# Reordered weight-split and norm-accumulation work on VectorE and ScalarE in the mixer's paired output-projection loop

A Trainium2 kernel in raw Bass, reviewed for correctness before it was run.

## The reference

~~~python
import jax, jax.numpy as jnp
from jax import lax
import numpy as np
D_MODEL = 1024
BATCH = 1
SEQ = 512
DEPTH = 1
HEAD_DIM = 64
N_HEADS_SB = 8
N_HEADS_FOX = 8
D_SB = N_HEADS_SB * HEAD_DIM
D_FOX = N_HEADS_FOX * HEAD_DIM
D_MIX = D_SB + D_FOX
D_IN = 3 * D_SB + 3 * D_FOX + N_HEADS_FOX
D_FF = 2816
D_PLE = 256
BLOCK_Q = 128
EPS = 1e-6
FFN_RES_WEIGHT = 0.5
FORGET_BIAS_INIT = 3.0
kernel_name = "hybrid_stickbreak_fox_macaron_block"
def rms_norm(x, g):
    xf = x.astype(jnp.float32)
    y = xf * lax.rsqrt(jnp.mean(xf * xf, axis=-1, keepdims=True) + EPS)
    return (y * g.astype(jnp.float32)).astype(x.dtype)
def swiglu(h, w_gate, w_up, w_down):
    return (jax.nn.silu(h @ w_gate) * (h @ w_up)) @ w_down
def split_heads(t, n_heads):
    b, s, _ = t.shape
    return t.reshape(b, s, n_heads, HEAD_DIM).transpose(0, 2, 1, 3)
def merge_heads(t):
    b, h, s, d = t.shape
    return t.transpose(0, 2, 1, 3).reshape(b, s, h * d)
def stick_breaking_block(q_blk, k_pre, v_pre, q_start):
    n_q = q_blk.shape[2]
    n_k = k_pre.shape[2]
    z = jnp.einsum('bhqd,bhkd->bhqk', q_blk.astype(jnp.float32), k_pre.astype(jnp.float32)) * (HEAD_DIM ** -0.5)
    t_idx = q_start + jnp.arange(n_q)[:, None]
    s_idx = jnp.arange(n_k)[None, :]
    causal = s_idx < t_idx
    log_1m_beta = jnp.where(causal, jax.nn.log_sigmoid(-z), 0.0)
    tail = lax.cumsum(log_1m_beta, axis=3, reverse=True) - log_1m_beta
    a = jnp.where(causal, jnp.exp(jax.nn.log_sigmoid(z) + tail), 0.0)
    return jnp.einsum('bhqk,bhkd->bhqd', a, v_pre.astype(jnp.float32))
def forgetting_block(q_blk, k_pre, v_pre, fcum_q, fcum_k, q_start):
    n_q = q_blk.shape[2]
    n_k = k_pre.shape[2]
    logits = jnp.einsum('bhqd,bhkd->bhqk', q_blk.astype(jnp.float32), k_pre.astype(jnp.float32)) * (HEAD_DIM ** -0.5)
    logits = logits + fcum_q[..., :, None] - fcum_k[..., None, :]
    t_idx = q_start + jnp.arange(n_q)[:, None]
    s_idx = jnp.arange(n_k)[None, :]
    logits = jnp.where(s_idx <= t_idx, logits, -jnp.inf)
    w = jax.nn.softmax(logits, axis=-1)
    return jnp.einsum('bhqk,bhkd->bhqd', w, v_pre.astype(jnp.float32))
def token_mixer(h, w_in, b_forget, sb_group_g, fox_group_g, w_out):
    b, s, _ = h.shape
    proj = h @ w_in
    o = np.cumsum([0, D_SB, D_SB, D_SB, D_FOX, D_FOX, D_FOX, N_HEADS_FOX])
    q_sb = split_heads(proj[..., o[0]:o[1]], N_HEADS_SB)
    k_sb = split_heads(proj[..., o[1]:o[2]], N_HEADS_SB)
    v_sb = split_heads(proj[..., o[2]:o[3]], N_HEADS_SB)
    q_fx = split_heads(proj[..., o[3]:o[4]], N_HEADS_FOX)
    k_fx = split_heads(proj[..., o[4]:o[5]], N_HEADS_FOX)
    v_fx = split_heads(proj[..., o[5]:o[6]], N_HEADS_FOX)
    f_logit = proj[..., o[6]:o[7]].astype(jnp.float32) + b_forget.astype(jnp.float32)
    fcum = lax.cumsum(jax.nn.log_sigmoid(f_logit), axis=1).transpose(0, 2, 1)
    outs_sb, outs_fx = [], []
    for i in range(s // BLOCK_Q):
        s0 = i * BLOCK_Q
        s1 = s0 + BLOCK_Q
        outs_sb.append(stick_breaking_block(q_sb[:, :, s0:s1], k_sb[:, :, :s1], v_sb[:, :, :s1], s0))
        outs_fx.append(forgetting_block(q_fx[:, :, s0:s1], k_fx[:, :, :s1], v_fx[:, :, :s1],
                                        fcum[:, :, s0:s1], fcum[:, :, :s1], s0))
    o_sb = merge_heads(jnp.concatenate(outs_sb, axis=2))
    o_fx = merge_heads(jnp.concatenate(outs_fx, axis=2))
    merged = jnp.concatenate([rms_norm(o_sb, sb_group_g), rms_norm(o_fx, fox_group_g)], axis=-1)
    return merged.astype(h.dtype) @ w_out
def setup_inputs(seed: int = 0) -> dict:
    key = jax.random.key(seed)
    ks = iter(jax.random.split(key, 32))
    def dense(shape, fan_in):
        return jax.random.normal(next(ks), (DEPTH,) + shape, jnp.float32) * (fan_in ** -0.5)
    def gain(dim):
        return 1.0 + 0.02 * jax.random.normal(next(ks), (DEPTH, dim), jnp.float32)
    inp = {}
    inp["x"] = jax.random.normal(next(ks), (BATCH, SEQ, D_MODEL), jnp.float32)
    inp["p"] = jax.random.normal(next(ks), (DEPTH, BATCH, SEQ, D_PLE), jnp.float32)
    inp["ffn1_pre_g"] = gain(D_MODEL)
    inp["ffn1_w_gate"] = dense((D_MODEL, D_FF), D_MODEL)
    inp["ffn1_w_up"] = dense((D_MODEL, D_FF), D_MODEL)
    inp["ffn1_w_down"] = dense((D_FF, D_MODEL), D_FF)
    inp["ffn1_post_g"] = gain(D_MODEL)
    inp["mix_pre_g"] = gain(D_MODEL)
    inp["w_in"] = dense((D_MODEL, D_IN), D_MODEL)
    inp["b_forget"] = FORGET_BIAS_INIT + 0.5 * jax.random.normal(next(ks), (DEPTH, N_HEADS_FOX), jnp.float32)
    inp["sb_group_g"] = gain(D_SB)
    inp["fox_group_g"] = gain(D_FOX)
    inp["w_out"] = dense((D_MIX, D_MODEL), D_MIX)
    inp["mix_post_g"] = gain(D_MODEL)
    inp["ffn2_pre_g"] = gain(D_MODEL)
    inp["ffn2_w_gate"] = dense((D_MODEL, D_FF), D_MODEL)
    inp["ffn2_w_up"] = dense((D_MODEL, D_FF), D_MODEL)
    inp["ffn2_w_down"] = dense((D_FF, D_MODEL), D_FF)
    inp["ffn2_post_g"] = gain(D_MODEL)
    inp["ple_pre_g"] = gain(D_MODEL)
    inp["w_ple_gate"] = dense((D_MODEL, D_MODEL), D_MODEL)
    inp["w_ple_proj"] = dense((D_PLE, D_MODEL), D_PLE)
    inp["ple_post_g"] = gain(D_MODEL)
    return inp
def reference(x, p, ffn1_pre_g, ffn1_w_gate, ffn1_w_up, ffn1_w_down, ffn1_post_g,
              mix_pre_g, w_in, b_forget, sb_group_g, fox_group_g, w_out, mix_post_g,
              ffn2_pre_g, ffn2_w_gate, ffn2_w_up, ffn2_w_down, ffn2_post_g,
              ple_pre_g, w_ple_gate, w_ple_proj, ple_post_g):
    for i in range(DEPTH):
        f1 = swiglu(rms_norm(x, ffn1_pre_g[i]), ffn1_w_gate[i], ffn1_w_up[i], ffn1_w_down[i])
        x = x + FFN_RES_WEIGHT * rms_norm(f1, ffn1_post_g[i])
        m = token_mixer(rms_norm(x, mix_pre_g[i]), w_in[i], b_forget[i],
                        sb_group_g[i], fox_group_g[i], w_out[i])
        x = x + rms_norm(m, mix_post_g[i])
        f2 = swiglu(rms_norm(x, ffn2_pre_g[i]), ffn2_w_gate[i], ffn2_w_up[i], ffn2_w_down[i])
        x = x + FFN_RES_WEIGHT * rms_norm(f2, ffn2_post_g[i])
        gate = jax.nn.sigmoid(rms_norm(x, ple_pre_g[i]) @ w_ple_gate[i])
        e = gate * (p[i] @ w_ple_proj[i])
        x = x + rms_norm(e, ple_post_g[i])
    return x
_drawn_inputs = setup_inputs
def setup_inputs(seed=0):
    import zlib
    import numpy as np
    out = dict(_drawn_inputs(seed))
    spreads = {}
    factors = {'ffn1_pre_g': 3.938,
     'ffn1_post_g': 5.565,
     'mix_pre_g': 3.333,
     'sb_group_g': 23.919,
     'fox_group_g': 24.442,
     'mix_post_g': 12.32,
     'ffn2_pre_g': 24.019,
     'ffn2_post_g': 37.685,
     'ple_pre_g': 33.9,
     'ple_post_g': 24.111}
    for name, (base, spread) in spreads.items():
        noise = np.random.default_rng([zlib.crc32(name.encode()), seed]).standard_normal(out[name].shape)
        drawn = base * np.exp(spread * noise) if base else spread * noise
        out[name] = __import__('jax').numpy.asarray(drawn.astype(out[name].dtype))
    for name, factor in factors.items():
        out[name] = (out[name] * factor).astype(out[name].dtype)
    return out
~~~

## The kernel before

This version passed the check below.

Parts that the change does not touch are left out, as marked.

~~~python
import concourse.bass as bass
from concourse import mybir
from contextlib import ExitStack
P = 128
SEQ = 512
D = 1024
DC = D // P
FF = 2816
FC = FF // P
HEADS = 8
HD = 64
TILES = HEADS // 2
D_PLE = 256
TB = SEQ // P
EPS = 1e-6
MASKED = -1e30
GAINS = [("ffn1_pre_g", 8), ("ffn1_post_g", 8), ("mix_pre_g", 8), ("sb_group_g", 4), ("fox_group_g", 4),
         ("mix_post_g", 8), ("ffn2_pre_g", 8), ("ffn2_post_g", 8), ("ple_pre_g", 8)]
GAIN_AT = {}
GAIN_ROWS = 0
for _name, _rows in GAINS:
    GAIN_AT[_name] = GAIN_ROWS
    GAIN_ROWS += _rows
SLOTS = 4
STEP_UNITS = 8
STEPS = FC // 2
UP_UNITS = STEPS * STEP_UNITS
DOWN_UNITS = 2 * FC
TILE_UNITS = 12
PARTS = DC
PAIR_UNITS = 3
OUT_UNITS = PARTS + PAIR_UNITS * (DC // 2)
EARLY = 6
FIRST_AHEAD = [(), (), (), (), (0,), (1,), (2, 3), (4, 5)]
TAIL_STEPS = 2
BODY_STEPS = STEPS - TAIL_STEPS
TAIL_UNITS = 4 * TAIL_STEPS
PLE_UNITS = 20
U_UP = [0, UP_UNITS + DOWN_UNITS + TILES * TILE_UNITS + OUT_UNITS]
U_DOWN = [u + UP_UNITS for u in U_UP]
U_MIX = U_DOWN[0] + DOWN_UNITS
U_OUT = U_MIX + TILES * TILE_UNITS
U_PAIR = U_OUT + PARTS
UNITS = U_DOWN[1] + DOWN_UNITS
MIX_PAIRS = [(0, 1), (2, 5), (3, 4)]
MIX_FIRST = [(0, 0), (0, 1), (1, 0), (1, 1), (0, 2), (1, 2), (2, 0), (2, 1), (3, 0), (2, 2), (3, 2), (3, 1)]
MIX_BANK = [5, 6, 7, 0, 1, 4]
Z_AT = {0: (0, 0, 512), 1: (1, 0, 384), 3: (1, 384, 128), 2: (2, 0, 256)}
Z_BANKS = [[0], [1, 3], [2]]
Z_W = [512, 512, 256]
Z_COLS = sum(Z_W)
PART_BANKS = [[(4, 7), (4,), (1,)], [(7,), (4, 0), (1,)]]
PART_AT = [[(0, 1), (2,), (3,)], [(4,), (5, 6), (7,)]]
L_AT = {3: (0, 0, 512), 2: (1, 0, 384), 0: (1, 384, 128), 1: (2, 0, 256)}
PROJ_BANK = [5, 6, 7, 4] * 2
GATE_BANK = [4, 5, 6, 7] * 2
XT_BANK = [1, 2, 3, 0] * 2
LAST_COLS = [slice(0, 256), slice(256, 512)]
LAST_BANK = 4
N_FFN1_PRE, N_FFN1_POST, N_MIX_PRE, N_SB, N_FOX, N_MIX_POST, N_FFN2_PRE, N_FFN2_POST, N_PLE_PRE = range(9)
SQ_AT = [0, 8, 16, 24, 28, 32, 40, 48, 56, 64]
def build(nc, t, out):
    f32, f32r = mybir.dt.float32, mybir.dt.float32r
    ALU, ACT, AX = mybir.AluOpType, mybir.ActivationFunctionType, mybir.AxisListType.X
    MUL, ADD, SUB, MAX, MIN = ALU.mult, ALU.add, ALU.subtract, ALU.max, ALU.min
    def ds(start, size):
        return bass.ds(start, size)
    with ExitStack() as ctx:
        def sb(name, shape, dt=f32):
            return ctx.enter_context(nc.sbuf_tensor(name, shape, dt))
        def sem(name):
            return ctx.enter_context(nc.semaphore(name))
# ... lines 73 to 93 left out
        H = [big[:, 0:FC, :], big[:, FC:2 * FC, :]]
# ... lines 95 to 128 left out
        bank = [ctx.enter_context(nc.psum_tensor(f"bank{i}", [P, SEQ], f32)) for i in range(8)]
        Z, O_BANK, G_BANK, L_BANKS, T_BANK = bank[0:3], bank[3], bank[4], [bank[5], bank[6]], bank[7]
# ... lines 131 to 156 left out
        part_hi, part_lo = sem("part_hi"), sem("part_lo")
        fox_done, y_half, y_out = sem("fox_done"), sem("y_half"), sem("y_out")
        p_t, p_copied, p_hi, p_lo = sem("p_t"), sem("p_copied"), sem("p_hi"), sem("p_lo")
        ple_loaded = [sem(f"ple_loaded{i}") for i in range(2)]
# ... lines 161 to 170 left out
        def _(sp):
# ... lines 172 to 289 left out
            for i in range(DC // 2):
                u = U_PAIR + PAIR_UNITS * i
                c = slice(2 * P * i, 2 * P * (i + 1))
                load_unit(u, u % SLOTS, w_out[:, TILES - 1:TILES, c], 1, 2 * P)
# ... lines 294 to 312 left out
        def _(pool):
# ... lines 314 to 335 left out
            def add_squares(n, chunks=DC):
# ... lines 337 to 340 left out
                for k in range(chunks):
                    at = SQ_AT[n] + k
                    pool.wait_ge(squared, at + 1)
                    if at:
# ... lines 345 to 361 left out
        CONSTS = 9
# ... lines 363 to 369 left out
        def _(act):
# ... lines 371 to 380 left out
            def ahead(base, i, stride, j):
# ... lines 382 to 386 left out
                else:
                    split_hi(16 * ((base + j) // SLOTS + 2) + i * (4 * stride), slot, after=base + j + 1 + stride * i)
            def squares(at, src, rows=slice(0, P), par=0):
                if not isinstance(at, int) or at >= 2:
                    act.wait_ge(added, at - 1)
                act.activation(sq[rows, par, :], src, ACT.Square).then_inc(squared, 1)
            def factor(n, slot, s_bank, count):
                act.wait_ge(summed, n + 1)
# ... lines 395 to 397 left out
            def prep(stage, n, gain, used, between=None):
# ... lines 399 to 401 left out
                for k in range(DC):
                    act.wait_ge(x_ready, DC * stage + k + 1)
                    act.activation(xg[:, 0, k, :], xT[:, k, :], ACT.Copy, scale=gains[:, g + k:g + k + 1]).then_inc(xg_hi, 1)
                    squares(SQ_AT[n] + k, xT[:, k, :], par=k % 2)
                    if between:
                        between(k)
# ... lines 408 to 434 left out
            def down(f):
# ... lines 436 to 458 left out
                for m in range(4):
                    if m == 3:
                        act.wait_ge(w_used, base + 4)
                    else:
                        act.wait_ge(y_done, 6 * f + m + 1)
                    squares(SQ_AT[n] + m, bank[m + 4][:, :], par=m % 2)
                for j in range(4, 7):
                    ahead(base, 0, 4, j)
# ... lines 467 to 469 left out
                for m in range(4, 8):
                    if m == 7:
                        act.wait_ge(w_used, base + 8)
                    else:
                        act.wait_ge(y_done, 6 * f + m)
                    squares(SQ_AT[n] + m, bank[m - 4][:, :], par=m % 2)
                ahead(base, 0, 4, 7)
                factor(n, 0, bank[4], D)
# ... lines 478 to 515 left out
            def mixer_tile(j, more):
                for hh in range(2):
# ... lines 518 to 526 left out
                    for b in range(3):
                        e = el[:, 512 * b:512 * b + Z_W[b]]
                        act.wait_ge(z_done, 3 * hd + b + 1)
                        act.activation(e, Z[b][:, 0:Z_W[b]], ACT.Abs).then_inc(absz, 1)
                        act.wait_ge(absz, 3 * hd + b + 1)
                        act.activation(e, e, ACT.Exp, scale=-1.0).then_inc(exp_z, 1)
                        act.wait_ge(exp_z, 3 * hd + b + 1)
                        act.activation(e, e, ACT.Ln, bias=1.0).then_inc(lnz, 1)
                    for b in range(3):
                        c = slice(512 * b, 512 * b + Z_W[b])
                        act.wait_ge(sp_full, 3 * hd + b + 1)
                        act.activation(sp_r[0][:, c], spf[:, c], ACT.Copy).then_inc(sp_hi, 1)
                    if hh == 0:
                        v_split(j, 1)
                    def softmax_exp(i, b):
                        lb, at, w = L_AT[b]
                        src = L_BANKS[lb % 2][:, at:at + w]
                        first = 512 * lb + at
                        act.wait_ge(neg_max, 4 * hd + (1, 3, 3, 4)[i])
                        act.activation(pr[:, first:first + w], src, ACT.Exp, bias=stat[:, 0, b:b + 1],
                                       accum_out=stat[:, 1, b:b + 1]).then_inc(p_exp, 1)
                    for i, b in enumerate((3, 2, 0)):
                        softmax_exp(i, b)
                    unit(0)
                    unit(1)
                    act.wait_ge(tri_done, hd + 1)
                    for b in range(3):
                        c = slice(512 * b, 512 * b + Z_W[b])
                        act.activation(el[:, c], Z[b][:, 0:Z_W[b]], ACT.Exp).then_inc(a_exp, 1)
                        act.wait_ge(a_exp, 3 * hd + b + 2)
                        act.activation(sp_r[0][:, c], el[:, c], ACT.Copy).then_inc(a_hi, 1)
                    softmax_exp(3, 1)
                    unit(2)
                    unit(3)
                    if hh == 1 and more:
                        qk_split(j + 1, 0)
                    def out_copy(kind):
                        act.wait_ge(o_done, 2 * hd + kind + 2)
                        act.activation(o_sum[halves[hh], kind, :], O_BANK[halves[0], :], ACT.Copy).then_inc(o_half, 1)
                    def out_hi(kind, gain):
                        if hh == 0:
                            return
                        act.wait_ge(o_added, 2 * hd + kind + 2)
                        g = gains[:, ds(GAIN_AT[gain] + j, 1)]
                        act.activation(oT[0][:, ds(j + 4 * kind, 1), :], o_sum[:, kind, :].unsqueeze(1), ACT.Copy,
                                       scale=g).then_inc(o_hi, 1)
                        act.wait_ge(added, SQ_AT[N_SB] + 2 * j + kind)
                        act.activation(o_sq, o_sum[:, kind, :], ACT.Square).then_inc(squared, 1)
                    out_copy(0)
                    for b in range(3):
                        c = slice(512 * b, 512 * b + Z_W[b])
                        act.wait_ge(pt_done, 3 * hd + b + 1)
                        act.activation(pt_r[0][:, c], (T_BANK, L_BANKS[1], L_BANKS[0])[b][:, 0:Z_W[b]],
                                       ACT.Copy).then_inc(pt_hi, 1)
                    out_hi(0, "sb_group_g")
                    unit(4)
                    if hh == 1 and more:
                        v_split(j + 1, 0)
                    unit(5)
                    if hh == 1 and more:
                        qk_split(j + 1, 1)
                    out_copy(1)
                    out_hi(1, "fox_group_g")
            act.wait_ge(consts, CONSTS)
            act.activation(const_r[:, :, :], const_in, ACT.Copy).then_inc(const_hi, 1)
            act.wait_ge(gains_ready, 1)
            def early(base, stride):
                def between(k):
                    if k >= 2:
                        ahead(base, 0, stride, k - 2)
                return between
            def first_units(k):
                if k < SLOTS:
                    split_hi(k, k)
                for j in FIRST_AHEAD[k]:
                    ahead(U_UP[0], 0, STEP_UNITS, j)
            prep(0, N_FFN1_PRE, "ffn1_pre_g", None, first_units)
            up(0, bank[7])
            down(0)
            prep(1, N_MIX_PRE, "mix_pre_g", U_DOWN[0], early(U_MIX, TILE_UNITS))
            mixer_start()
            act.sem_inc(a_exp, 1)
            with act.Fori(0, TILES - 1) as j:
                mixer_tile(j, True)
            mixer_tile(TILES - 1, False)
            for i in range(DC // 2):
                base = U_PAIR + PAIR_UNITS * i
                ahead(base, 0, 0, 0)
                ahead(base, 0, 0, 1)
                if i == 0:
                    factor(N_SB, 0, bank[6], D // 2)
                    factor(N_FOX, 1, bank[7], D // 2)
                for a in range(2):
                    act.wait_ge(y_out, 2 * i + a + 1)
                    squares(SQ_AT[N_MIX_POST] + 2 * i + a, y_sb[:, 2 * i + a, :], par=a)
                ahead(base, 0, 0, 2)
            factor(N_MIX_POST, 0, bank[0], D)
            prep(2, N_FFN2_PRE, "ffn2_pre_g", U_UP[1], early(U_UP[1], STEP_UNITS))
            up(1, bank[7])
            down(1)
            def e_copy(r):
                act.wait_ge(e_done, r + 1)
                half, b = divmod(r, TB)
                act.activation(e_tok[TB * half + b], bank[PROJ_BANK[r]][:, :], ACT.Copy).then_inc(e_copied, 1)
            def e_copies(k):
                for r in (2 * k + 1, 2 * k + 2):
                    if r < 2 * TB:
                        e_copy(r)
                if k == 5:
                    act.wait_ge(e_done, 2 * TB)
            act.wait_ge(w_lo, UNITS)
            e_copy(0)
            prep(3, N_PLE_PRE, "ple_pre_g", None, e_copies)
            act.wait_ge(summed, N_PLE_PRE + 1)
            act.activation(cols[:, 0, :], bank[0][:, 0:TB], ACT.Ln, bias=eps_col[:, :], scale=1.0 / D).then_inc(pre_ln, 1)
            act.wait_ge(pre_ln, 1)
            act.activation(cols[:, 0, :], cols[:, 0, :], ACT.Exp, scale=-0.5).then_inc(pre_ready, 1)
            act.wait_ge(pre_ready, 1)
            act.wait_ge(x_ready, 4 * DC)
            act.wait_ge(ple_lo, PLE_UNITS)
            act.wait_ge(added, SQ_AT[N_PLE_PRE + 1])
            for b in range(TB):
                last = b == TB - 1
                def sigmoid(r, c=slice(0, SEQ), done=0):
                    act.wait_ge(gate_done, r + 1 + done)
                    if r >= 4:
                        act.wait_ge(out_stored[r % 4], 16)
                    act.activation(sig[r % 4][:, c], gate_bank(r, c)[:, c], ACT.Sigmoid,
                                   scale=cols[:, 0, b:b + 1]).then_inc(sig_done, 1)
                def square(r):
                    half = r % 2
                    act.wait_ge(e_out, r + 1)
                    if r >= 2:
                        act.wait_ge(e_squared, r - 1)
                    act.activation(sq[:, half, :], e_tok[TB * half + b], ACT.Square,
                                   accum_out=cols[:, 1 + half, b:b + 1]).then_inc(e_squared, 1)
                sigmoid(2 * b)
                if last:
                    square(2 * b)
                    for i, c in enumerate(LAST_COLS):
                        sigmoid(2 * b + 1, c, i)
                else:
                    sigmoid(2 * b + 1)
                act.preload_act_table_set("natural_log_exp_and_others")
                if not last:
                    square(2 * b)
                    square(2 * b + 1)
                act.wait_ge(post_sum, b + 1)
                act.activation(cols[:, 3, b:b + 1], cols[:, 3, b:b + 1], ACT.Ln, bias=eps_col[:, :], scale=1.0 / D).then_inc(post_ln, 1)
                act.wait_ge(post_ln, b + 1)
                act.activation(cols[:, 3, b:b + 1], cols[:, 3, b:b + 1], ACT.Exp, scale=-0.5).then_inc(post_ready, 1)
        @block.vector
        def _(dve):
            def lo_of(at, slot):
                dve.wait_ge(w_hi, at)
                dve.tensor_tensor(w_slot(1, slot, 0, 4 * P), w_raw[:, slot, :], plain(w_slot(0, slot, 0, 4 * P)),
                                  SUB).then_inc(w_lo, 1)
            def ahead(base, i, stride, j):
                if isinstance(i, int) and base + stride * i + j + SLOTS >= UNITS:
                    return
                slot = (base + j + (stride * i if isinstance(i, int) else 0)) % SLOTS
                lo_of(base + j + SLOTS + 1 + stride * i, slot)
            def zero_acc(n, slot):
                if n:
                    dve.wait_ge(summed, n)
                dve.memset(acc[:, slot, :], 0.0).then_inc(acc_zero, 1)
            def add(n_zero, at, slot=0, src=None, par=0):
                dve.wait_ge(acc_zero, n_zero)
                dve.wait_ge(squared, at + 1)
                if not isinstance(at, int) or at:
                    dve.wait_ge(added, at)
                dve.tensor_tensor(acc[:, slot, :], acc[:, slot, :], sq[:, par, :] if src is None else src, ADD).then_inc(added, 1)
            def low(stage, k, gain):
                g = GAIN_AT[gain]
                dve.wait_ge(xg_hi, DC * stage + k + 1)
                dve.scalar_tensor_tensor(xg[:, 1, k, :], xT[:, k, :], gains[:, g + k:g + k + 1],
                                         plain(xg[:, 0, k, :]), MUL, SUB).then_inc(xg_lo, 1)
            def into_x(stage, n, gain, source, pre_gain, between=None):
                g = GAIN_AT[gain]
                dve.wait_ge(rms_ready, n + 1)
                for m in range(DC):
                    if m == 1:
                        zero_acc(n + 1, 0)
                    tmp = gu[2 + m % 2]
                    at = DC * (stage - 1) + m + 1
                    dve.scalar_tensor_tensor(tmp, source(m), gains[:, g + m:g + m + 1], rms[:, 0, :], MUL, MUL)\
                       .then_inc(y_scaled, 1)
                    if m:
                        low(stage, m - 1, pre_gain)
                    dve.wait_ge(y_scaled, at)
                    dve.tensor_tensor(xT[:, m, :], xT[:, m, :], tmp, ADD).then_inc(x_ready, 1)
                    if m:
                        add(n + 2, SQ_AT[n + 1] + m - 1, par=(m - 1) % 2)
                    if m and between:
                        between(m - 1)
                low(stage, DC - 1, pre_gain)
                add(n + 2, SQ_AT[n + 1] + DC - 1, par=(DC - 1) % 2)
                if between:
                    between(DC - 1)
# ... lines 726 to 762 left out
            def down(f):
# ... lines 764 to 783 left out
                for m in range(4):
                    add(n + 1, SQ_AT[n] + m, par=m % 2)
                    dve.tensor_copy(y_low[:, m, :], bank[m + 4][:, :]).then_inc(y_copied, 1)
                for j in range(4, 7):
# ... lines 788 to 791 left out
                for m in range(4, 8):
                    add(n + 1, SQ_AT[n] + m, par=m % 2)
                ahead(base, 0, 4, 7)
            def hold_tile_column(c, src):
# ... lines 796 to 846 left out
            def mixer_tile(j, more):
                for hh in range(2):
# ... lines 849 to 869 left out
                    if hh == 0:
                        v_split(j, 1)
                    def softmax_max(b):
                        lb, at, w = L_AT[b]
                        dve.reduce_max(stat[:, 0, b:b + 1], L_BANKS[lb % 2][:, at:at + w], AX, negate=True).then_inc(neg_max, 1)
                    project_out(0)
                    dve.wait_ge(l_done, 3 * hd + 1)
                    softmax_max(3)
                    dve.wait_ge(l_done, 3 * hd + 2)
                    softmax_max(2)
                    softmax_max(0)
                    def normalise(i, b):
                        lb, at, w = L_AT[b]
                        c = slice(512 * lb + at, 512 * lb + at + w)
                        dve.wait_ge(p_exp, 4 * hd + i + 1)
                        dve.reciprocal(stat[:, 2, b:b + 1], stat[:, 1, b:b + 1]).then_inc(rcp, 1)
                        dve.wait_ge(rcp, 4 * hd + i + 1)
                        dve.tensor_scalar(pr[:, c], pr[:, c], stat[:, 2, b:b + 1], None, MUL).then_inc(p_scaled, 1)
                    for i, b in enumerate((3, 2, 0)):
                        normalise(i, b)
                    unit(0)
                    unit(1)
                    dve.wait_ge(l_done, 3 * hd + 3)
                    softmax_max(1)
                    for b in range(3):
                        c = slice(512 * b, 512 * b + Z_W[b])
                        dve.wait_ge(a_hi, 3 * hd + b + 1)
                        dve.tensor_tensor(sp_r[1][:, c], el[:, c], plain(sp_r[0][:, c]), SUB).then_inc(a_lo, 1)
                    normalise(3, 1)
                    unit(2)
                    project_out(1)
                    unit(3)
                    if hh == 1 and more:
                        qk_split(j + 1, 0)
                    def out_sum(kind):
                        dve.wait_ge(o_half, 2 * hd + kind + 1)
                        dve.tensor_tensor(o_sum[halves[hh], kind, :], O_BANK[halves[1], :], o_sum[halves[hh], kind, :],
                                          ADD).then_inc(o_added, 1)
                    def out_lo(kind, gain):
                        if hh == 0:
                            return
                        dve.wait_ge(o_hi, 2 * j + kind + 1)
                        dve.scalar_tensor_tensor(oT[1][:, ds(j + 4 * kind, 1), :].squeeze(1), o_sum[:, kind, :],
                                                 gains[:, ds(GAIN_AT[gain] + j, 1)],
                                                 plain(oT[0][:, ds(j + 4 * kind, 1), :].squeeze(1)), MUL, SUB).then_inc(o_out, 1)
                        add(N_FOX + 1, SQ_AT[N_SB] + 2 * j + kind, slot=kind, src=o_sq)
                    out_sum(0)
                    for b in range(3):
                        c = slice(512 * b, 512 * b + Z_W[b])
                        dve.wait_ge(pt_hi, 3 * hd + b + 1)
                        dve.tensor_tensor(pt_r[1][:, c], (T_BANK, L_BANKS[1], L_BANKS[0])[b][:, 0:Z_W[b]],
                                          plain(pt_r[0][:, c]), SUB).then_inc(pt_lo, 1)
                    out_lo(0, "sb_group_g")
                    unit(4)
                    if hh == 1 and more:
                        v_split(j + 1, 0)
                    project_out(2)
                    unit(5)
                    if hh == 1 and more:
                        qk_split(j + 1, 1)
                    out_sum(1)
                    out_lo(1, "fox_group_g")
            first = GAINS[0][1]
            dve.wait_ge(gains_t, 1)
            dve.tensor_copy(gains[:, 0:first], bank[7][:, 0:first]).then_inc(gains_ready, 1)
            for k in range(DC + 1):
                if k < DC:
                    dve.wait_ge(x_t, k + 1)
                    dve.tensor_copy(xT[:, k, :], bank[k][:, :]).then_inc(x_ready, 1)
                if k:
                    low(0, k - 1, "ffn1_pre_g")
                    if k - 1 < SLOTS:
                        lo_of(k, k - 1)
                    for j in FIRST_AHEAD[k - 1]:
                        ahead(U_UP[0], 0, STEP_UNITS, j)
            dve.wait_ge(gains_t, 2)
            dve.tensor_copy(gains[:, first:GAIN_ROWS], bank[4][:, first:GAIN_ROWS]).then_inc(gains_ready, 1)
            dve.wait_ge(gains_ready, 2)
            for name in ("ffn1_post_g", "ffn2_post_g"):
                post = gains[:, GAIN_AT[name]:GAIN_AT[name] + DC]
                dve.tensor_scalar(post, post, 0.5, None, MUL).then_inc(gains_ready, 1)
            up(0)
            down(0)
            into_x(1, N_FFN1_POST, "ffn1_post_g", lambda m: y_low[:, m, :] if m < 4 else bank[m - 4][:, :],
                   "mix_pre_g", early(U_MIX, TILE_UNITS))
            mixer_start()
            dve.sem_inc(o_added, 1)
            with dve.Fori(0, TILES - 1) as j:
                mixer_tile(j, True)
            mixer_tile(TILES - 1, False)
            for i in range(DC // 2):
                base = U_PAIR + PAIR_UNITS * i
                banks = bank[4 * (i % 2):4 * (i % 2) + 4]
                def out_half(half, a):
                    dve.tensor_tensor(gu[2 * a + half], banks[2 * half + a][:, :], rms[:, half, :], MUL).then_inc(y_half, 1)
                ahead(base, 0, 0, 0)
                if i == 0:
                    zero_acc(N_MIX_POST, 0)
                else:
                    for a in range(2):
                        add(N_MIX_POST + 1, SQ_AT[N_MIX_POST] + 2 * i - 2 + a, par=a)
                if i == 0:
                    ahead(base, 0, 0, 1)
                    dve.wait_ge(rms_ready, N_FOX + 1)
                dve.wait_ge(w_used, base + 1)
                for a in range(2):
                    out_half(0, a)
                if i:
                    ahead(base, 0, 0, 1)
                for a in range(2):
                    if a == 0:
                        dve.wait_ge(fox_done, i + 1)
                    else:
                        dve.wait_ge(w_used, base + 3)
                    out_half(1, a)
                    dve.wait_ge(y_half, 4 * i + 3 + a)
                    dve.tensor_tensor(y_sb[:, 2 * i + a, :], gu[2 * a], gu[2 * a + 1], ADD).then_inc(y_out, 1)
                if i == DC // 2 - 1:
                    for a in range(2):
                        add(N_MIX_POST + 1, SQ_AT[N_MIX_POST] + 2 * i + a, par=a)
                ahead(base, 0, 0, 2)
            into_x(2, N_MIX_POST, "mix_post_g", lambda m: y_sb[:, m, :], "ffn2_pre_g", early(U_UP[1], STEP_UNITS))
            up(1)
            down(1)
            into_x(3, N_FFN2_POST, "ffn2_post_g", lambda m: y_low[:, m, :] if m < 4 else bank[m - 4][:, :],
                   "ple_pre_g")
            dve.wait_ge(g_post_loaded, 16)
            dve.wait_ge(e_copied, 2 * TB)
            for b in range(TB):
                last = b == TB - 1
                def gated(r, c=slice(0, SEQ), done=0):
                    half = r % 2
                    dve.wait_ge(sig_done, r + 1 + done)
                    dve.tensor_tensor(e_tok[TB * half + b][:, c], e_tok[TB * half + b][:, c], sig[r % 4][:, c],
                                      MUL).then_inc(e_out, 1)
                    dve.wait_ge(e_out, r + 1 + done)
                def gained(r, c=slice(0, SEQ)):
                    half = r % 2
                    dve.tensor_tensor(sig[r % 4][:, c], e_tok[TB * half + b][:, c],
                                      g_post[:, 512 * half + c.start:512 * half + c.stop], MUL).then_inc(eg_out, 1)
                def finish(r, c=slice(0, SEQ)):
                    dve.scalar_tensor_tensor(sig[r % 4][:, c], sig[r % 4][:, c], cols[:, 3, b:b + 1], bank[XT_BANK[r]][:, c],
                                             MUL, ADD).then_inc(out_ready, 1)
                gated(2 * b)
                gained(2 * b)
                if last:
                    r = 2 * b + 1
                    for i, c in enumerate(LAST_COLS):
                        gated(r, c, i)
                        e = e_tok[TB + b][:, c]
                        dve.scalar_tensor_tensor(sq[:, 1, c], e, 1.0, e, MUL, MUL, accum_out=stat[:, 0, i:i + 1])\
                           .then_inc(e_squared, 1)
                        if i == 0:
                            gained(r, c)
                            dve.wait_ge(e_squared, 2 * b + 2)
                            dve.tensor_tensor(cols[:, 2, b:b + 1], cols[:, 1, b:b + 1], stat[:, 0, 0:1], ADD)\
                               .then_inc(post_part, 1)
                    dve.wait_ge(e_squared, 2 * b + 3)
                    dve.wait_ge(post_part, 1)
                    dve.tensor_tensor(cols[:, 3, b:b + 1], cols[:, 2, b:b + 1], stat[:, 0, 1:2], ADD).then_inc(post_sum, 1)
                    gained(r, LAST_COLS[1])
                else:
                    gated(2 * b + 1)
                    gained(2 * b + 1)
                    dve.wait_ge(e_squared, 2 * b + 2)
                    dve.tensor_tensor(cols[:, 3, b:b + 1], cols[:, 1, b:b + 1], cols[:, 2, b:b + 1], ADD).then_inc(post_sum, 1)
                dve.wait_ge(eg_out, 2 * b + 2 + last)
                dve.wait_ge(post_ready, b + 1)
                dve.wait_ge(xt_done, 2 * b + 1)
                finish(2 * b)
                dve.wait_ge(xt_done, 2 * b + 2)
                for c in LAST_COLS if last else (slice(0, SEQ),):
                    finish(2 * b + 1, c)
        @block.tensor
        def _(pe):
            def product(dst, w_hi_ap, w_lo_ap, m_hi, m_lo, start, stop):
                pe.matmul(dst, w_hi_ap, m_hi, start=start, stop=False, skip_group_check=True)
                pe.matmul(dst, w_lo_ap, m_hi, start=False, stop=False, skip_group_check=True)
                return pe.matmul(dst, w_hi_ap, m_lo, start=False, stop=stop, skip_group_check=True)
            def blocks(dst, slot, col, m_hi, m_lo, start, stop):
                return product(dst, w_slot(0, slot, col), w_slot(1, slot, col), m_hi, m_lo, start, stop)
            def first_blocks(k_at, dsts, slot, cols):
                pe.wait_ge(xg_hi, k_at + 1)
                for dst, col in zip(dsts, cols):
                    pe.matmul(dst, w_slot(0, slot, col), xg[:, 0, 0, :], start=True, stop=False, skip_group_check=True)
                    pe.matmul(dst, w_slot(1, slot, col), xg[:, 0, 0, :], start=False, stop=False, skip_group_check=True)
                pe.wait_ge(xg_lo, k_at + 1)
                for dst, col in zip(dsts, cols):
                    pe.matmul(dst, w_slot(0, slot, col), xg[:, 1, 0, :], start=False, stop=False, skip_group_check=True)
            def sum_rows(n, s_bank, slot=0):
                pe.wait_ge(added, SQ_AT[n + 1])
                pe.matmul(s_bank[:, :], ones[:, :], acc[:, slot, :], start=True, stop=True).then_inc(summed, 1)
            def x_in_transpose(half):
                pe.wait_ge(x_loaded[half], 16)
                for k in range(4 * half, 4 * half + 4):
                    if k == 7:
                        pe.wait_ge(gains_ready, 1)
                    for b in range(TB):
                        last = pe.transpose(bank[k][:, b * P:(b + 1) * P], x_in[:, b, k * P:(k + 1) * P], ident[:, :])
                    last.then_inc(x_t, 1)
            def up(f, stage):
                n = N_FFN1_PRE if f == 0 else N_FFN2_PRE
                def step(s, st, number):
                    for q in range(4):
                        for kind in range(2):
                            j = 2 * q + kind
                            pe.wait_ge(w_lo, U_UP[f] + j + 1 + STEP_UNITS * s)
                            if number == 0 and j < 2 and f == 0:
                                pe.wait_ge(x_ready, 2 * j + 2)
                            if number == 1 and j == 0 and f == 0:
                                pe.wait_ge(gains_ready, 4)
                            if number == 1 and j == 1:
                                pe.wait_ge(ln_done, n + 1)
                            if number >= 2 and q == 0:
                                pe.wait_ge(up_out, 2 * STEPS * f + 2 * s - 2)
                            for kk in range(2):
# ... lines 1086 to 1145 left out
            def mixer_start():
                started = set()
                pe.wait_ge(y_copied, 4)
                for j, (kp, cp) in enumerate(MIX_FIRST):
                    pe.wait_ge(w_lo, U_MIX + j + 1)
                    for kk in range(2):
# ... lines 1152 to 1157 left out
                        for cc in range(2):
                            c = MIX_PAIRS[cp][cc]
                            if c not in started:
                                started.add(c)
                                if MIX_BANK[c] == 4:
                                    pe.wait_ge(ln_done, N_FFN1_POST + 1)
# ... lines 1164 to 1322 left out
            for i in range(DC // 2):
                base = U_PAIR + PAIR_UNITS * i
                banks = bank[4 * (i % 2):4 * (i % 2) + 4]
                if i == 0:
# ... lines 1327 to 1329 left out
                if i >= 2:
                    pe.wait_ge(y_out, 2 * i - 2)
                pe.wait_ge(w_lo, base + 1)
                for a in range(2):
# ... lines 1334 to 1341 left out
                for q in range(2):
# ... lines 1343 to 1350 left out
                    if i == 0 and q == 0:
                        pe.wait_ge(added, SQ_AT[N_FOX + 1])
                        pe.matmul(bank[6][:, :], ones[:, :], acc[:, 0, :], start=True, stop=True).then_inc(summed, 1)
                        pe.matmul(bank[7][:, :], ones[:, :], acc[:, 1, :], start=True, stop=True).then_inc(summed, 1)
            sum_rows(N_MIX_POST, bank[0])
            up(1, 2)
            down(1)
# ... lines 1358 to 1386 left out
            for k in range(DC):
                pe.wait_ge(xg_lo, 3 * DC + k + 1)
                pe.wait_ge(ple_lo, 4 + 2 * k + 2)
                for r in range(4):
                    gate(r, k)
            pe.wait_ge(added, SQ_AT[N_PLE_PRE + 1])
            for b in range(TB):
                last = pe.matmul(bank[0][:, b:b + 1], acc[:, 0, b * P:(b + 1) * P], ones[:, 0:1], start=True, stop=True)
# ... lines 1395 to 1409 left out
NAMES = ["x", "p", "ffn1_pre_g", "ffn1_w_gate", "ffn1_w_up", "ffn1_w_down", "ffn1_post_g", "mix_pre_g", "w_in",
         "b_forget", "sb_group_g", "fox_group_g", "w_out", "mix_post_g", "ffn2_pre_g", "ffn2_w_gate", "ffn2_w_up",
         "ffn2_w_down", "ffn2_post_g", "ple_pre_g", "w_ple_gate", "w_ple_proj", "ple_post_g"]
def kernel(**inputs):
# ... lines 1414 to 1418 left out
    for name in NAMES:
        arrays[f"in_{name}"] = np.ascontiguousarray(inputs[name])
        tensors[name] = nc.dram_tensor(f"in_{name}", arrays[f"in_{name}"].shape, mybir.dt.float32, kind="ExternalInput").ap()
    out = nc.dram_tensor("out_x", (1, SEQ, D), mybir.dt.float32, kind="ExternalOutput").ap()
# ... lines 1423 to 1426 left out
~~~

## The change

The loop over four column pairs of the output projection scales the stick-breaking and forgetting halves, adds them into `y_sb`, and keeps the four-slot weight pipeline fed for the next pairs. The change lets VectorE evacuate the stick-breaking banks of a new pair as soon as TensorE has finished them, and moves the previous pair's last weight split, its square accumulations and the next splits behind that. In every pair but the last, ScalarE prepares the pair's third weight unit between its two squares, so that the split is ready when VectorE asks for it. An explicit wait on `y_out` guards the `gu` scratch tiles, because the accumulations no longer stand between a pair's sum and the next pair's first product.

~~~diff
--- before.py
+++ after.py
@@ -618,9 +618,10 @@
                     factor(N_FOX, 1, bank[7], D // 2)
                 for a in range(2):
                     act.wait_ge(y_out, 2 * i + a + 1)
                     squares(SQ_AT[N_MIX_POST] + 2 * i + a, y_sb[:, 2 * i + a, :], par=a)
-                ahead(base, 0, 0, 2)
+                    if a == (i == DC // 2 - 1):
+                        ahead(base, 0, 0, 2)
             factor(N_MIX_POST, 0, bank[0], D)
             prep(2, N_FFN2_PRE, "ffn2_pre_g", U_UP[1], early(U_UP[1], STEP_UNITS))
             up(1, bank[7])
             down(1)
@@ -961,21 +962,23 @@
                 base = U_PAIR + PAIR_UNITS * i
                 banks = bank[4 * (i % 2):4 * (i % 2) + 4]
                 def out_half(half, a):
                     dve.tensor_tensor(gu[2 * a + half], banks[2 * half + a][:, :], rms[:, half, :], MUL).then_inc(y_half, 1)
-                ahead(base, 0, 0, 0)
                 if i == 0:
+                    ahead(base, 0, 0, 0)
                     zero_acc(N_MIX_POST, 0)
-                else:
-                    for a in range(2):
-                        add(N_MIX_POST + 1, SQ_AT[N_MIX_POST] + 2 * i - 2 + a, par=a)
-                if i == 0:
                     ahead(base, 0, 0, 1)
                     dve.wait_ge(rms_ready, N_FOX + 1)
                 dve.wait_ge(w_used, base + 1)
                 for a in range(2):
+                    if i:
+                        dve.wait_ge(y_out, 2 * i - 1 + a)
                     out_half(0, a)
                 if i:
+                    ahead(base - PAIR_UNITS, 0, 0, 2)
+                    for a in range(2):
+                        add(N_MIX_POST + 1, SQ_AT[N_MIX_POST] + 2 * i - 2 + a, par=a)
+                    ahead(base, 0, 0, 0)
                     ahead(base, 0, 0, 1)
                 for a in range(2):
                     if a == 0:
                         dve.wait_ge(fox_done, i + 1)
@@ -986,9 +989,9 @@
                     dve.tensor_tensor(y_sb[:, 2 * i + a, :], gu[2 * a], gu[2 * a + 1], ADD).then_inc(y_out, 1)
                 if i == DC // 2 - 1:
                     for a in range(2):
                         add(N_MIX_POST + 1, SQ_AT[N_MIX_POST] + 2 * i + a, par=a)
-                ahead(base, 0, 0, 2)
+                    ahead(base, 0, 0, 2)
             into_x(2, N_MIX_POST, "mix_post_g", lambda m: y_sb[:, m, :], "ffn2_pre_g", early(U_UP[1], STEP_UNITS))
             up(1)
             down(1)
             into_x(3, N_FFN2_POST, "ffn2_post_g", lambda m: y_low[:, m, :] if m < 4 else bank[m - 4][:, :],
~~~

## The check

The check is the build for the chip, then a run in the instruction-level simulator with its race detector on. The run must end, and the outputs must be finite and agree with the reference within bounds. The ways it can end:

A. it passes
B. a data race: two accesses to the same memory (SBUF, PSUM or DRAM) that nothing orders, a PSUM bank conflict among them
C. a semaphore race: a wait that different increments can meet, or an increment or clear that is not ordered with a wait and can change what the wait sees
D. deadlock or hang: instructions wait on each other for ever, whether the build finds the cycle, the simulator stops, or the run times out
E. NaN or inf turns up in an output or on the way
F. wrong values: finite, but they differ from the reference by more than the check allows
G. a read of memory that was never written or still holds another tile's data, or an access out of bounds
H. the build refuses the kernel: no space, an operand or instruction that the hardware rules do not allow, or a check of the builder such as low-precision accumulation
I. the chip stops the program with an error

## The review, before the run

**Unit numbering.** `U_PAIR` is 188, so `base` is 188, 191, 194, 197. `ahead(base, 0, 0, j)` prepares unit `base + j + 4`.
- VectorE after the change: i=0 does 192, 193. i=1 does 194, 195, 196. i=2 does 197, 198, 199. i=3 does 200, 201, 202 and, at its end, 203.
- ScalarE keeps the order 192 to 203.
- `ahead(base - PAIR_UNITS, 0, 0, 2)` at i=1 waits for `w_hi` 195, which is unit 194.
- No unit is skipped or doubled. The last `ahead(base, 0, 0, 2)` sits inside the `if i == DC // 2 - 1` block, and `early(U_UP[1], ...)` continues at 204.

**Deadlock, the largest risk of a reorder.**
- VectorE now waits for `w_used` of `base + 1` before it prepares the previous pair's third unit. Pair i's first unit must therefore already be split.
- Unit 191 is split before the loop, 194 in i=1, 197 in i=2. Each is ready one trip before TensorE needs it.
- Pair i's other two units also come one trip early: 192 and 193 in i=0, 195 and 196 in i=1, 198 and 199 in i=2.
- VectorE at i=1 waits for `w_hi` 197. ScalarE needs `w_used` 193 for that, so TensorE must consume unit 192, whose `w_lo` was set in i=0.
- ScalarE's new position for the third split waits for `w_used` of `base + 3` between the squares. TensorE reaches that count with units already split, and `y_out` for a=1 needs the same count, so no cycle appears.

**Squares and accumulations.** `SQ_AT[N_MIX_POST]` is 32.
- Square 34 (i=1, a=0) needs `added` 33. VectorE issues add 32 in i=1 before it produces `y_out` 3, for which ScalarE waits first.
- Add 33 needs `squared` 34, which ScalarE delivers in i=0 from `y_out` 2 and `added` 32.
- In the last pair, squares 38 and 39 need `added` 37 and 38. Both come from the adds inside i=3, before the final adds.
- The `sq` parity is unchanged, and `zero_acc` stays in i=0 ahead of every add.

**`gu` reuse, the place that deserves the least trust.**
- `out_half(0, a)` overwrites `gu[2a]`, which the previous pair's `y_sb` sum reads. The old order came through `add` waiting on `squared`, which itself followed `y_out`. That order is gone from this spot.
- The replacement `dve.wait_ge(y_out, 2 * i - 1 + a)` gives 1 and 2 at i=1, exactly the previous pair's sums for a=0 and a=1.
- `out_half(1, a)` comes after both waits, so `gu[2a + 1]` is covered too. `y_half` still counts four per trip against waits for 4i+3 and 4i+4.

**PSUM.**
- `out_half(0, a)` reads `banks[a]` after `w_used` of `base + 1`, while TensorE writes the other two banks of the group.
- TensorE returns to a bank group after `y_out` of `2i - 2`. That count implies every `out_half` of pair i-2, through the `y_half` wait.
- At i=1, banks 6 and 7 still depend on TensorE ordering against the factor reads. Some of that code is not shown, but neither the units nor the waits feeding it move.

**Weight slots.**
- ScalarE overwrites a high slot only after `w_used` of the unit four earlier. VectorE follows `w_hi`, so its write of the low slot inherits that order.
- If raw loads wait for `w_lo` four units earlier, every load has its count in time: 198 needs 195 from i=1, 200 needs 197 from i=1, 203 needs 200 from i=2.

**Other.**
- The only VectorE work that moves earlier is `out_half(0, a)`. Its inputs are the bank and `rms[:, 0, :]`, which was awaited in i=0.
- On ScalarE only the third split moves ahead of square a=1, and the two share no buffer visible here.
- Shapes, dtypes and the order of the floating-point adds are unchanged. No new tile or instruction form appears.
- `y_out` is incremented by VectorE alone, so no foreign increment can meet its waits.

Chances: A 93%, B 3%, C 1%, D 2%, E 0%, F 0.5%, G 0.2%, H 0.2%, I 0.1%.

Forecast: A.

## The result

The version passed the check. It also gave the right result on a Trainium2 chip.

## An earlier try

An earlier version of this change failed with a data race:

~~~text
RaceCondition: Single-core race (core 0)
WRITE(scratch) without proper synchronization with prior op READ(scratch) which is DVE instruction #660, but this WRITE is only synchronized with DVE instructions through #659.
Prior Instruction I-3046 : DVE TensorTensor wait:S[y_half]>=4 out=[dt.float32@scratch_set+3072:[[6912, 128], [1, 512]]] in=[dt.float32@scratch_set+1024:[[6912, 128], [1, 512]], dt.float32@scratch_set+1536:[[6912, 128], [1, 512]]] op=AluOpType.add  update:S[y_out]++1
Current Instruction I-3049 : DVE TensorTensor out=[dt.float32@scratch_set+1024:[[6912, 128], [1, 512]]] in=[dt.float32@bank5_set:[[512, 128], [1, 512]], dt.float32@rms_set:[[1024, 128], [1, 512]]] op=AluOpType.mult  update:S[y_half]++1
~~~

From that version to this one:

~~~diff
--- before.py
+++ after.py
@@ -964,18 +964,20 @@
                 def out_half(half, a):
                     dve.tensor_tensor(gu[2 * a + half], banks[2 * half + a][:, :], rms[:, half, :], MUL).then_inc(y_half, 1)
                 if i == 0:
                     ahead(base, 0, 0, 0)
                     zero_acc(N_MIX_POST, 0)
                     ahead(base, 0, 0, 1)
                     dve.wait_ge(rms_ready, N_FOX + 1)
                 dve.wait_ge(w_used, base + 1)
                 for a in range(2):
+                    if i:
+                        dve.wait_ge(y_out, 2 * i - 1 + a)
                     out_half(0, a)
                 if i:
                     ahead(base - PAIR_UNITS, 0, 0, 2)
                     for a in range(2):
                         add(N_MIX_POST + 1, SQ_AT[N_MIX_POST] + 2 * i - 2 + a, par=a)
                     ahead(base, 0, 0, 0)
                     ahead(base, 0, 0, 1)
                 for a in range(2):
                     if a == 0:
~~~

## Which parts matter

Each of these was run through the same check:

- the change without its part at lines 622 to 622 (from `ahead(base, 0, 0, 2)`) of the kernel before: passed the check
- the change without its part at lines 965 to 971 (from `ahead(base, 0, 0, 0)`) of the kernel before: failed with a data race ("RaceCondition: Single-core race (core 0) / READ(w_raw) without proper synchronization with prior op WRITE(w_raw) that updates raw_loaded2 to 800, but this READ only waited on raw_loaded2 >= 784. The prior op is SDMA packets on HWDGE queue of SP (qSPDynamicHW) engines 0,1,2,3,4,5,6,7,8,9,10,11,12,13,14,15 (#263 on engine 0). / Prior Instruction I-396 :  SP DMACopy wait:S[w_lo]>=195 out=[dt.float32@w_raw_set+1024:[[2048, 128], [256, 2], [1, 256]]] in=[dt.float32@in_w_out_set+525056:[[1024, 128], [131072, 2], [1, 256]]] queue=qSPDynamicHW mode=Copy oob_is_e")
- the change without its part at lines 976 to 978 (from `out_half(0, a)`) of the kernel before: failed with a data race ("RaceCondition: Single-core race (core 0) / WRITE(scratch) without proper synchronization with prior op READ(scratch) which is DVE instruction #660, but this WRITE is only synchronized with DVE instructions through #659. / Prior Instruction I-3046 : DVE TensorTensor wait:S[y_half]>=4 out=[dt.float32@scratch_set+3072:[[6912, 128], [1, 512]]] in=[dt.float32@scratch_set+1024:[[6912, 128], [1, 512]], dt.float32@scratch_set+1536:[[6912, 128], [1, 512]]] op=AluOpType.add  update:S[y_out]++1")

## Why

The check passed, and the trip order of three counts explains why.

**Reuse of `gu`.** In trip i-1 the sum of `gu[2 * a]` and `gu[2 * a + 1]` reads, in the first of them, the scratch tile that trip i's `out_half(0, a)` overwrites. Before the change the link was indirect. The sum raised `y_out`, ScalarE's square waited for that, and VectorE's `add` waited on `squared` before the next first half. Moving the adds behind `out_half(0, a)` cuts this chain. The line `dve.wait_ge(y_out, 2 * i - 1 + a)` replaces it. At i=1 it asks for 1 and 2, which are trip 0's two sums.

The earlier try lacked only that wait, and it raced. The tool text can be placed by counting:
- The prior instruction waits for `y_half` 4. That is 4i+3+a with i=0 and a=1, so it is trip 0's second sum and reads `gu[2]` and `gu[3]`.
- The current one reads bank 5, which is `banks[1]` of `bank[4:8]`. That makes it `out_half(0, 1)` at i=1, writing `gu[2]`.

The write was ordered only through #659, while the reader is #660. In code order `out_half(1, 1)` stands just before that sum, and the sum's own `y_half` wait covers it. The a=0 sum comes earlier still. The tool did not name the a=0 write, although it comes first in trip 1. For the tool, the decisive wait there is therefore the one for a=1. A version with only that wait was not run.

**Order of the weight splits.** VectorE now splits 192 and 193 in trip 0, then 194 to 196, 197 to 199 and 200 to 203. The order matters as much as the total, because a load is gated by the bare count `w_lo`.

The run that kept the old head of the loop shows this. Its third split was already moved, so trip 1 would begin with unit 195 while unit 194 was still unsplit. It also kept the new lines behind `out_half(0, a)`, so from trip 1 on each pair's first split and the adds stand in it twice, but the count below needs only the early 195. Units 0 to 193 give a count of 194, and unit 195 makes it 195.

The failing load waits for `w_lo` 195 and brings slot 2 to 800, which is 16 times 50. The fiftieth unit in slot 2 is 4 × 49 + 2 = 198. It therefore overwrites unit 194's raw data. The reader had waited only for 784, the load of unit 194. The reader's own line is cut off, so that it is VectorE's split of 194 is inferred from the order. In the passing version 194 comes first, and 195 counts mean that units 0 to 194 are split.

**Adds and squares.** Each add is issued once. Adds 32 and 33 run in trip 1 before `y_out` 3, for which ScalarE's square 34 waits. The last pair's adds follow at the end of trip 3.

**PSUM.** TensorE returns to a bank group after `pe.wait_ge(y_out, 2 * i - 2)`. Each sum waited on `y_half`, and the count 4i+4 covers all four reads of the trip.

**What was not needed.** Leaving ScalarE's third split after both squares also passed. That part of the change is not needed to pass the check.

**Not settled.** The run without lines 976 to 978 dropped the adds and two splits together with the wait. Only the earlier try isolates the wait. A version without the re-indented final `ahead(base, 0, 0, 2)` was not run. The orders around banks 6 and 7 in trip 1 rest on the pass and on code that is partly left out.

## On a chip

This version also gave the right result on a Trainium2 chip, so what stays open is other timings and repeated runs, about which nothing is shown. Whether the version without the `y_out` wait would go wrong on silicon was not run. The VectorE page of the Trainium skill reports stale same-engine reads after writes without a semaphore, but the hazard here is a write after a read, which it does not measure.

## The review in hindsight

The forecast was right. Two steps decided it: the list of splits per trip ("i=1 does 194, 195, 196"), and the `gu` paragraph, which named the lost order through `add` and `squared` and checked that the new wait gives 1 and 2. The earlier try failed at exactly that place.

One point was looser than it read, and one leaves out a detail. "If raw loads wait for `w_lo` four units earlier, every load has its count in time" tests only that the count arrives, not that it cannot arrive too early. The run with the old loop head shows that second side. A split done ahead of an older one opens the load onto data still to be read. The review's list has the right order, but the review does not say that the order is what makes the count safe.

The `gu` paragraph is right, and treats the waits for a=0 and a=1 alike. The sum for a=1 itself waits for `y_half` 4, a count reached only after the a=0 sum was issued. The tool accepted the a=0 write and stopped at a=1. This changes nothing in the verdict.

## What to carry to other kernels

When work moves within one engine's stream, check which waits it carried for its neighbours: the moved adds had ordered a scratch tile's next write behind its last read, through another engine. Put an explicit wait in their place, even for the same engine, and check its number on the first trip that needs it and on the later ones. Where a load is gated by a bare count of finished units, keep the units in order, because doing a later one first can reach the count while an older buffer is still unread.
